# A change to a kernel

A Trainium2 kernel in raw Bass. Each change is traced through the code before it is run; then its result is given, and at the end why.

## The inputs

From the reference program:

~~~python
D_MODEL = 2048
BATCH = 1
SEQ = 256
DEPTH = 1
PLE_DIM = 256
EPS = 1e-6
SSM_EXPAND = 2
D_INNER = SSM_EXPAND * D_MODEL
SSM_HEAD_DIM = 64
SSM_HEADS = D_INNER // SSM_HEAD_DIM
SSM_GROUPS = 8
HEADS_PER_GROUP = SSM_HEADS // SSM_GROUPS
D_STATE = 128
CONV_WIDTH = 4
CHUNK = 128
CONV_DIM = D_INNER + 2 * SSM_GROUPS * D_STATE
D_POOL = D_MODEL
POOL_WINDOWS = (2, 4, 8, 16)
POOL_GROUPS = len(POOL_WINDOWS)
POOL_GROUP_DIM = D_POOL // POOL_GROUPS
D_FF = ((8 * D_MODEL // 3 + 255) // 256) * 256
IN_PROJ_DIM = D_INNER + CONV_DIM + SSM_HEADS + D_POOL + 2 * D_MODEL
kernel_name = "hybrid_ssd_pool_gated_block"
_drawn_inputs = setup_inputs
def setup_inputs(seed: int = 0) -> dict:
    key = jax.random.key(seed)
    ks = jax.random.split(key, 24)
    f32 = jnp.float32
    def nrm(k, shape, scale):
        return jax.random.normal(k, shape, f32) * scale
    def gain(k, shape):
        return 1.0 + 0.1 * jax.random.normal(k, shape, f32)
    dt0 = jnp.exp(jax.random.uniform(ks[5], (DEPTH, SSM_HEADS), f32, math.log(1e-3), math.log(1e-1)))
    dt_bias = dt0 + jnp.log(-jnp.expm1(-dt0))
    a_log = jnp.log(jax.random.uniform(ks[6], (DEPTH, SSM_HEADS), f32, 1.0, 16.0))
    return {
        "x": nrm(ks[0], (BATCH, SEQ, D_MODEL), 1.0),
        "p": nrm(ks[1], (DEPTH, BATCH, SEQ, PLE_DIM), 1.0),
        "w_in": nrm(ks[2], (DEPTH, D_MODEL, IN_PROJ_DIM), D_MODEL ** -0.5),
        "conv_w": nrm(ks[3], (DEPTH, CONV_WIDTH, CONV_DIM), CONV_WIDTH ** -0.5),
        "conv_b": nrm(ks[4], (DEPTH, CONV_DIM), 0.02),
        "dt_bias": dt_bias,
        "a_log": a_log,
        "d_skip": gain(ks[7], (DEPTH, SSM_HEADS)),
        "ssm_norm_g": gain(ks[8], (DEPTH, D_INNER)),
        "w_ssm_out": nrm(ks[9], (DEPTH, D_INNER, D_MODEL), D_INNER ** -0.5),
        "w_pool_grp": nrm(ks[10], (DEPTH, POOL_GROUPS, POOL_GROUP_DIM, POOL_GROUP_DIM), POOL_GROUP_DIM ** -0.5),
        "pool_scale": gain(ks[11], (DEPTH, D_POOL)),
        "w_pool_out": nrm(ks[12], (DEPTH, D_POOL, D_MODEL), D_POOL ** -0.5),
        "w_mix_out": nrm(ks[13], (DEPTH, D_MODEL, D_MODEL), D_MODEL ** -0.5),
        "g_pre_mix": gain(ks[14], (DEPTH, D_MODEL)),
        "g_post_mix": gain(ks[15], (DEPTH, D_MODEL)),
        "g_pre_ffn": gain(ks[16], (DEPTH, D_MODEL)),
        "g_post_ffn": gain(ks[17], (DEPTH, D_MODEL)),
        "w_ffn_in": nrm(ks[18], (DEPTH, D_MODEL, 2 * D_FF), D_MODEL ** -0.5),
        "w_ffn_out": nrm(ks[19], (DEPTH, D_FF, D_MODEL), D_FF ** -0.5),
        "w_ple_proj": nrm(ks[20], (DEPTH, PLE_DIM, D_MODEL), PLE_DIM ** -0.5),
        "w_ple_gate": nrm(ks[21], (DEPTH, D_MODEL, D_MODEL), D_MODEL ** -0.5),
    }
def setup_inputs(seed=0):
    import zlib
    import numpy as np
    out = dict(_drawn_inputs(seed))
    spreads = {}
    factors = {'conv_b': 3.431}
    for name, (base, spread) in spreads.items():
        noise = np.random.default_rng([zlib.crc32(name.encode()), seed]).standard_normal(out[name].shape)
        drawn = base * np.exp(spread * noise) if base else spread * noise
        out[name] = __import__('jax').numpy.asarray(drawn.astype(out[name].dtype))
    for name, factor in factors.items():
        out[name] = (out[name] * factor).astype(out[name].dtype)
    return out
~~~

## The kernel

This version passes the check below. Parts that the changes do not touch are left out, as marked.

~~~python
from contextlib import ExitStack
import numpy as np
import concourse.bass as bass
from concourse import mybir
from concourse.bass import ds
F32 = mybir.dt.float32
F32R = mybir.dt.float32r
ACT = mybir.ActivationFunctionType
ALU = mybir.AluOpType
AX = mybir.AxisListType
P = 128
T = 256
D = 2048
DI = 4096
GROUPS, HEADS, HD = 8, 8, 64
NH = GROUPS * HEADS
CH = 128
CONV = DI + 2 * GROUPS * CH
TAPS = 4
FF = 5632
PLE = 256
EPS = 1e-6
WINDOWS = (2, 4, 8, 16)
CW = 512
NB = CW // P
KB = D // P
NQ = D // CW
# ... lines 28 to 30 left out
RING = 4
Q_DT = 0
Q_BC = Q_DT + 1
Q_SSD = Q_BC + 4 * 2
Q_POOL = Q_SSD + GROUPS * 4
Q_PO = Q_POOL + 2 * 5
Q_SO = Q_PO + NQ * 4
Q_MIX = Q_SO + NQ * 6
Q_FF = Q_MIX + NQ * 2
NFF = FF // CW
Q_FO = Q_FF + NFF * 4
FO_UNITS = FF // (2 * P)
Q_PP = Q_FO + NQ * FO_UNITS // 4
Q_PG = Q_PP + 1
C_BC = 0
C_SSD = C_BC + 4
C_POOL = C_SSD + 2 * GROUPS
C_PO = C_POOL + 8
C_SO = C_PO + 2 * NQ
C_MIX = C_SO + 2 * NQ
C_FF = C_MIX + NQ
C_FO = C_FF + 2 * NFF
C_PP = C_FO + NQ
C_PG = C_PP + NQ
V_PRE_MIX, V_POST_MIX, V_PRE_FFN, V_POST_FFN, V_POOL, V_SSM = 0, KB, 2 * KB, 3 * KB, 4 * KB, 5 * KB
N_VECS = 5 * KB + DI // P
NCB = CONV // P
RMS_X, RMS_MIX, RMS_X1, RMS_F = range(4)
DT_STEPS = 12
CONV_STEPS = NB * TAPS
Y_STEPS = NB + 3
POOL_STEPS = NB + 3
class Chain:
    def __init__(self, engine, sem, done=0):
        self.engine, self.sem, self.start, self.n = engine, sem, done, 0
    def step(self, instruction):
        instruction.then_inc(self.sem, 1)
        self.n += 1
        return self.n
    def wait(self, n=None):
        self.engine.wait_ge(self.sem, self.start + (self.n if n is None else n))
def build(nc, x, p, w_in, conv_w, conv_b, dt_bias, a_log, d_skip, ssm_norm_g, w_ssm_out,
# ... lines 73 to 79 left out
    cum_dram = nc.dram_tensor("cum_scratch", (NH, T), F32, kind="Internal").ap()
    xT_dram = nc.dram_tensor("xT_scratch", (P, KB, T), F32, kind="Internal").ap()
    SBUF0 = (nc.sbuf_base + 63) // 64 * 64
    def place(name, shape, dt, kb):
        return nc.alloc_sbuf_tensor_at(name, [P] + shape, dt, offset=SBUF0 + int(kb * 1024)).ap()
# ... lines 85 to 99 left out
    decay = place("decay", [HEADS, T], F32, 112)
# ... lines 101 to 116 left out
    tok_cum = place("tok_cum", [2, NH], F32, 155.5)
# ... lines 118 to 160 left out
    with ctx:
        acc = [ctx.enter_context(nc.psum_tensor(f"acc{i}", [P, NB, T], F32)) for i in range(2)]
        bank4 = ctx.enter_context(nc.psum_tensor("bank4", [P, 512], F32))
        bank5 = ctx.enter_context(nc.psum_tensor("bank5", [P, 512], F32))
        pair = ctx.enter_context(nc.psum_tensor("pair", [P, NB, T], F32))
        def sem(name):
            return ctx.enter_context(nc.semaphore(name))
# ... lines 168 to 184 left out
        cb_done, cb_taken, bn_taken, b_ready = sem("cb_done"), sem("cb_taken"), sem("bn_taken"), sem("b_ready")
        end_ready, seg_ready, decay_ready, w_ready = sem("end_ready"), sem("seg_ready"), sem("decay_ready"), sem("w_ready")
        xtr_done, xdt_ready, xend_ready = sem("xtr_done"), sem("xdt_ready"), sem("xend_ready")
        state_done, state_ready, y_done = sem("state_done"), sem("state_ready"), sem("y_done")
# ... lines 189 to 200 left out
        def _(sp):
            def unit(q, k, src, cols=CW):
                u = 4 * q + k
                if not (isinstance(u, int) and u < RING):
                    sp.wait_ge(w_lo_done, u - RING + 1)
                dst = w_raw[:, k % RING, :, :].rearrange("p a n -> p (a n)")[:, 0:src.shape[1] * cols]
                sp.dma_start(dst.rearrange("p (k n) -> p k n", n=cols), src).then_inc(w_landed[k % RING], 16)
            def chunk(q, k0, w, col, blocks, row0=0, after=None):
                for k in range(blocks // 2):
                    r = row0 + 2 * P * k
                    unit(q, k0 + k, w[r:r + 2 * P, ds(col, CW)].rearrange("(k p) n -> p k n", p=P))
                    if after:
                        after(k)
            for j in range(NQ):
                sp.dma_start(x_in[:, :, ds(CW * j, CW)], x_rows[:, :, ds(CW * j, CW)]).then_inc(x_landed[j], 16)
            at = 0
            for v in (g_pre_mix, g_post_mix, g_pre_ffn, g_post_ffn, pool_scale, ssm_norm_g):
# ... lines 218 to 224 left out
            sp.dma_start(head_col[0:NH, 0:1], dt_bias[0].rearrange("(h a) -> h a", a=1)).then_inc(vec_landed, 16)
            sp.dma_start(head_col[0:NH, 1:2], a_log[0].rearrange("(h a) -> h a", a=1)).then_inc(vec_landed, 16)
            sp.dma_start(dsk_row[:, :], d_skip.to_broadcast([P, NH])).then_inc(vec_landed, 16)
            for k in range(4):
                unit(Q_DT, k, w_in[CW * k:CW * k + CW, DT0:DT0 + P].rearrange("(k p) n -> p k n", p=P), P)
            chunk(Q_BC, 0, w_in, XBC0 + DI, KB)
            with sp.Fori(1, 4) as c:
                chunk(Q_BC + 2 * c, 0, w_in, XBC0 + DI + CW * c, KB)
            def group(up, first):
                g, q = up - 1, Q_SSD - 4 + 4 * up
                chunk(q, 0, w_in, XBC0 - CW + CW * up, KB)
                def decays(k):
                    if k == 4:
                        if first:
                            sp.wait_ge(cum_stored, 16)
                        else:
                            sp.wait_ge(y_done, g)
                            sp.wait_ge(y_gated, g)
                        rows = cum_dram[ds(HEADS * g, HEADS), :]
                        sp.dma_start(decay[:, :, :], rows.unsqueeze(0).to_broadcast([P, HEADS, T])).then_inc(cum_landed, 16)
                        for half in range(2):
                            odd = rows.rearrange("(b h) t -> h b t", h=2)[half:half + 1, :, CH:T]
                            sp.dma_start(ecum[HD * half:HD * half + HD, :, :],
                                         odd.to_broadcast([HD, NB, CH])).then_inc(cum_landed, 16)
                chunk(q, 8, w_in, CW * up + (Z0 - CW), KB, after=decays)
            group(1, True)
# ... lines 251 to 258 left out
            def gated(q, gate_col, w, up, blocks):
                chunk(q, 0, w_in, gate_col - CW + CW * up, KB)
                chunk(q, 8, w, CW * up - CW, blocks)
# ... lines 262 to 289 left out
        def _(pool):
# ... lines 291 to 302 left out
            pool.affine_select(out=mask[:, :], in_=mask[:, :], compare_op=ALU.is_ge, fill=0.0, base=0,
                               pattern=[[1, CH]], channel_multiplier=-1).then_inc(consts, 1)
        N_CONSTS = 4 + sum(WINDOWS) + 2
        @block.tensor
        def _(pe):
            def mm(o, l, r, first, last=True):
                return nc.tensor.matmul(o, lhsT=l, rhs=r, start=first, stop=last, skip_group_check=True)
            def turn(o, i, rows=P):
                return nc.tensor.transpose(o, i, ident[0:rows, 0:rows])
            def unit_products(q, k0, k, blocks, hi, lo, accum, columns):
                s = (k0 + k) % RING
                for a in range(2):
                    b = 2 * k + a
                    for n in columns:
                        o = accum[:, n, :]
                        wh = w_hi[:, s, a, P * n:P * n + P]
                        wl = w_lo[:, s, a, P * n:P * n + P]
                        mm(o, wh, hi[:, b, :], b == 0 and n % 2 == 0, False)
                        mm(o, wh, lo[:, b, :], False, False)
                        last = mm(o, wl, hi[:, b, :], False, b == blocks - 1)
                return last
            def product(c, q, k0, blocks, hi, lo, accum, wait_for=None, after=None, halves=False):
                if not (isinstance(c, int) and c < 2):
                    pe.wait_ge(acc_taken, c - 1)
                units = blocks // 2
                for k in range(units):
                    if wait_for:
                        wait_for(k)
                    if not halves or k < units - RING:
                        pe.wait_ge(w_lo_done, 4 * q + k0 + k + 1)
                    elif k == units - RING:
                        for late in range(k, units):
                            pe.wait_ge(w_lo_done, 4 * q + k0 + late + 1)
                            last = unit_products(q, k0, late, blocks, hi, lo, accum, (0, 1))
                        last.then_inc(half_done, 1)
                    columns = (2, 3) if halves and k >= units - RING else range(NB)
                    unit_products(q, k0, k, blocks, hi, lo, accum, columns).then_inc(unit_used, 1)
                    if after:
                        after(k)
            def sum_squares(stage, j, sq, o):
                pe.wait_ge(sq_ready, NQ * stage + j + 1)
                for n in range(NB):
                    last = mm(o, mean_w[:, :], sq[:, j % 2, n, :], j == 0 and n == 0, j == NQ - 1 and n == NB - 1)
                last.then_inc(sq_used, 1)
# ... lines 347 to 377 left out
            def by_token(k):
                if k == 5:
                    pe.wait_ge(dt_steps, DT_STEPS)
                    for i, t in enumerate((dt_T, cum_T)):
                        for a in range(2):
                            last = turn(bank5[:, P * i + NH * a:P * i + NH * a + NH],
                                        t[0:NH, P * a:P * a + P], NH)
                    last.then_inc(tok_done, 1)
# ... lines 386 to 388 left out
            product(C_BC + 3, Q_BC + 6, 0, KB, h_hi, h_lo, acc[1])
            def scan_turns(p_):
                pe.wait_ge(conv_out, 5 + p_)
                pe.wait_ge(cb_taken, p_ + 1)
                pe.wait_ge(bn_taken, p_ + 1)
                for i, bank in enumerate((bank4, bank5)):
                    for n in range(NB):
                        last = turn(bank[:, P * n:P * n + P], xs[:, n, CH * i:CH * i + CH])
                last.then_inc(xtr_done, 1)
            def intra(p_, i):
                for r in range(HEADS):
                    half, n = r % 2, r // 2
                    last = mm(pair[HD * half:HD * half + HD, n, CH * i:CH * i + CH],
                              xdt[:, i, r, :], decay[:, r, CH * i:CH * i + CH], True)
                return last
            def scan_first(p_):
                pe.wait_ge(xdt_ready, 2 * p_ + 2)
                pe.wait_ge(w_ready, p_ + 1)
                intra(p_, 0)
                pe.wait_ge(xend_ready, p_ + 1)
                mm(bank4[:, :], bn[:, :], xend[:, :, :].rearrange("p h d -> p (h d)"), True).then_inc(state_done, 1)
            def scan_second(p_):
                intra(p_, 1)
                pe.wait_ge(state_ready, p_ + 1)
                for n in range(NB):
                    last = mm(bank5[:, CH * n:CH * n + CH], state[:, P * n:P * n + P],
                              bc[:, ds(GROUPS + p_, 1), CH:T].rearrange("p a t -> p (a t)"), True)
                last.then_inc(y_done, 1)
            def y_squares(p_):
                pe.wait_ge(ysum_ready, p_ + 1)
                mm(pair[:, 0, :], mean_w[:, :], ysum[:, :], True).then_inc(yss_done, 1)
            def bc_products(g, first):
                pe.wait_ge(b_ready, g + 1)
                if not first:
                    pe.wait_ge(state_ready, g)
                    pe.wait_ge(y_gated, g)
                for i in range(2):
                    tokens = slice(CH * i, CH * i + CH)
                    mm(bank4[:, tokens], b_own[:, tokens],
                       bc[:, ds(GROUPS + g, 1), tokens].rearrange("p a t -> p (a t)"), True)
                turn(bank5[:, 0:CH], b_own[:, 0:CH]).then_inc(cb_done, 1)
            def group(g, c, q, own, lag, srcs=None):
                p_ = g - 1
                def a_side(k):
                    if lag:
                        if k == 0:
                            scan_turns(p_)
                        if k == 2:
                            scan_first(p_)
                        if k == 4:
                            scan_second(p_)
                def b_side(k):
                    if lag and k == 1:
                        y_squares(p_)
                    if own and k == 4:
                        bc_products(g, not lag)
                product(c, q, 0, KB, h_hi, h_lo, acc[0], after=a_side)
                product(c + 1, q, 8, KB, h_hi, h_lo, acc[1], after=b_side)
            group(0, C_SSD, Q_SSD, True, False)
            with pe.Fori(1, GROUPS) as g:
                group(g, C_SSD + 2 * g, Q_SSD + 4 * g, True, True)
            for h in range(2):
                c, q = C_POOL + 4 * h, Q_POOL + 5 * h
                group(GROUPS, c, q, False, h == 0)
                for i in range(2):
                    product(c + 2 + i, q, 16 + 2 * i, NB, pool_hi[:, i], pool_lo[:, i], acc[i],
                            wait_for=lambda k: pe.wait_ge(fam["op_pool"][2], 2 * h + i + 1))
            def yp_quarter(k):
                pe.wait_ge(fam["op_yp"][2], k // 2 + 1)
# ... lines 458 to 475 left out
            def x1_squares(k):
                if k % 2:
                    sum_squares(RMS_X1, k // 2, sq1, bank5[:, 0:T])
                if k == 7:
                    pe.wait_ge(p_landed, 16)
                    for n in range(2):
                        for a in range(2):
                            last = turn(pair[:, n, P * a:P * a + P], p_in[:, a, P * n:P * n + P])
                    last.then_inc(pt_done, 1)
# ... lines 485 to 501 left out
            def rows_out(j):
                pe.wait_ge(o_ready, j + 1)
                if not (isinstance(j, int) and j == 0):
                    pe.wait_ge(rows_ready, j)
                for a in range(2):
                    for n in range(NB):
                        last = turn(pair[:, 2 * a:2 * a + 2, :].rearrange("p b t -> p (b t)")[:, P * n:P * n + P],
                                    o_T[:, n, P * a:P * a + P])
                last.then_inc(ot_done, 1)
# ... lines 511 to 522 left out
        def _(act):
            def f(o, i, fn=ACT.Copy, **kw):
                return nc.scalar.activation(o, i, fn, **kw)
            def hi_units(q, k0, n, after=None, cols=2 * CW):
                for k in range(k0, k0 + n):
                    u = 4 * q + k
                    act.wait_ge(w_landed[k % RING], 16 * (q + k // RING) + 16)
                    if not (isinstance(u, int) and u < RING):
                        act.wait_ge(unit_used, u - RING + 1)
                    src = w_raw[:, k % RING, :, :].rearrange("p a n -> p (a n)")[:, 0:cols]
                    dst = w_hi[:, k % RING, :, :].rearrange("p a n -> p (a n)")[:, 0:cols]
                    f(dst, src).then_inc(w_hi_done, 1)
                    if after:
                        after(k - k0)
            def hi_part(name, n, o, i):
                act.wait_ge(fam[name][0], n)
                f(o, i).then_inc(fam[name][1], 1)
            def summed(q, k_end):
                act.wait_ge(unit_used, 4 * q + k_end)
            def root(stage, o, mean, eps):
                act.wait_ge(sq_used, NQ * stage + NQ)
                f(o, mean, ACT.Sqrt, bias=eps).then_inc(std_ready, 1)
# ... lines 545 to 562 left out
            def conv_take(n, q, k_end, accum):
                summed(q, k_end)
                if not (isinstance(n, int) and n == 0):
                    act.wait_ge(conv_out, n)
                f(xraw[:, :, :], accum[:, :, :]).then_inc(acc_taken, 1)
            def conv_tanhs(n):
                act.wait_ge(conv_acc, CONV_STEPS * (n + 1))
                f(xraw[:, :, :], xs[:, :, :], ACT.Tanh).then_inc(conv_tanh, 1)
            def softplus(k):
                if k == 4:
                    act.wait_ge(dt_steps, 2)
                    f(dt_e[0:NH, :], dt_r[0:NH, :], ACT.Exp, scale=-1.0).then_inc(dt_exp, 1)
                if k == 5:
                    act.wait_ge(dt_steps, 3)
                    f(dt_ln[0:NH, :], dt_u[0:NH, :], ACT.Ln).then_inc(dt_log, 1)
                if k == 7:
                    act.wait_ge(dt_steps, DT_STEPS)
                    act.dma_start(cum_dram, cum_T[0:NH, :]).then_inc(cum_stored, 16)
            hi_units(Q_BC, 0, 8, after=softplus)
            for c in range(1, 4):
                def conv_before(k):
                    if k == 3:
                        conv_take(c - 1, Q_BC + 2 * c, 0, acc[(c - 1) % 2])
                    if k == 7:
                        conv_tanhs(c - 1)
                hi_units(Q_BC + 2 * c, 0, 8, after=conv_before)
            def scan_part(k, p_, q):
                if k == 0:
                    act.wait_ge(cb_done, p_ + 1)
                    f(bn[:, :], bank5[:, 0:CH]).then_inc(bn_taken, 1)
                if k == 1:
                    act.wait_ge(cum_landed, 48 * (p_ + 1))
                    act.wait_ge(seg_ready, p_ + 1)
                    f(to_end[:, :], to_end[:, :], ACT.Exp)
                    f(ecum[:, :, :], ecum[:, :, :], ACT.Exp)
                    f(decay[:, :, :], decay[:, :, :], ACT.Exp).then_inc(decay_ready, 1)
                if k == 3:
                    summed(q, 0)
                    f(zraw[:, :, :], acc[1][:, :, :])
                    f(ztanh[:, :, :], acc[1][:, :, :], ACT.Tanh, scale=0.5).then_inc(acc_taken, 1)
                if k == 6:
                    act.wait_ge(state_done, p_ + 1)
                    f(state[:, :], bank4[:, :]).then_inc(state_ready, 1)
                if k == 10:
                    act.wait_ge(y_gated, p_ + 1)
                    f(ztanh[:, :, :], yg[:, :, :], ACT.Square).then_inc(ysq_ready, 1)
                if k == 12:
                    act.wait_ge(yss_done, p_ + 1)
                    f(yrstd[:, :], pair[:, 0, :], ACT.Sqrt, bias=EPS).then_inc(ystd_ready, 1)
                if k == 15:
                    hi_part("op_y", p_ + 1, y_hi[:, ds(4 * p_, 4), :], yg[:, :, :])
            def group(g, lag):
                q = Q_SSD + 4 * g
                def at(k):
                    if lag:
                        scan_part(k, g - 1, q)
                    elif k == 3:
                        conv_take(3, q, 0, acc[1])
                    elif k == 7:
                        conv_tanhs(3)
                    if k == 8:
                        act.wait_ge(conv_out, 4)
                        if lag:
                            act.wait_ge(cb_done, g)
                        f(b_own[:, :], bc[:, ds(g, 1), :].rearrange("p a t -> p (a t)")).then_inc(b_ready, 1)
                    if k == 11:
                        conv_take(4 + g, q, 8, acc[0])
                    if k == 14:
                        conv_tanhs(4 + g)
                hi_units(q, 0, 16, after=at)
# ... lines 633 to 636 left out
            def yp_take(m, q, k_end, accum):
                summed(q, k_end)
                act.wait_ge(fam["op_pool"][2], 2 * (m // 2) + 2)
                if m % 2:
                    act.wait_ge(fam["op_yp"][2], m)
                for n in range(NB):
                    col = V_POOL + NB * m + n
                    last = f(uraw[:, n, :], accum[:, n, :], scale=vecs[:, col:col + 1])
                last.then_inc(acc_taken, 1)
                act.wait_ge(acc_taken, C_POOL + 4 * (m // 2) + 2 + m % 2 + 1)
                f(yp_hi[:, NB * m:NB * m + NB, :], uraw[:, :, :]).then_inc(fam["op_yp"][1], 1)
# ... lines 648 to 671 left out
            def gate_take(m, q):
                summed(q, 8)
                if not (isinstance(m, int) and m == 0):
                    act.wait_ge(merged, m)
                f(gate[:, :, :], acc[0][:, :, :], ACT.Tanh, scale=0.5).then_inc(acc_taken, 1)
            def prod_take(m, q):
                summed(q, 0)
                f(prod[:, :, :], acc[1][:, :, :]).then_inc(acc_taken, 1)
            def po(j, q, first):
                def at(k):
                    if first and k == 1:
                        yp_take(2, q, -2, acc[0])
                    if first and k == 4:
                        yp_take(3, q, 0, acc[1])
                    if not first and k == 3:
                        prod_take(j - 1, q)
                    if k == 11:
                        gate_take(j, q)
                hi_units(q, 0, 16, after=at)
# ... lines 691 to 693 left out
            def so(j, q, first):
                def at(k):
                    if k == 3:
                        prod_take(NQ + j - 1, q)
                    if k == 6 and not first:
                        hi_part("op_m", j, m_hi[:, ds(4 * (j - 1), 4), :], prod[:, :, :])
                    if k == 11:
                        gate_take(NQ + j, q)
                hi_units(q, 0, 24, after=at)
# ... lines 703 to 705 left out
            def post_take(stage, j, q, k_end, accum, squares, gain):
                summed(q, k_end)
                if j >= 2:
                    act.wait_ge(sq_used, NQ * stage + j - 1)
                f(squares[:, j % 2], accum[:, :, :], ACT.Square).then_inc(sq_ready, 1)
                for n in range(NB):
                    col = gain + NB * j + n
                    last = f(fg[:, NB * j + n, :], accum[:, n, :], scale=vecs[:, col:col + 1])
                last.then_inc(acc_taken, 1)
            for j in range(NQ):
                q = Q_MIX + 2 * j
                def at(k):
                    if j == 0 and k == 3:
                        prod_take(2 * NQ - 1, q)
                    if j == 0 and k == 6:
                        hi_part("op_m", NQ, m_hi[:, KB - NB:KB, :], prod[:, :, :])
                    if j > 0 and k == 3:
                        if j == 1:
                            act.wait_ge(fam["op_m"][2], NQ)
                        post_take(RMS_MIX, j - 1, q, 0, acc[(j - 1) % 2], sq1, V_POST_MIX)
                hi_units(q, 0, 8, after=at)
            def last_quarter(half, ready, count):
                act.wait_ge(ready, count)
                if half == 0:
                    act.wait_ge(sq_used, NQ * RMS_MIX + NQ - 2)
                blocks = slice(2 * half, 2 * half + 2)
                f(sq1[:, (NQ - 1) % 2, blocks], acc[1][:, blocks, :],
                  ACT.Square).then_inc((sq_half, sq_ready)[half], 1)
                for n in (2 * half, 2 * half + 1):
                    b = NB * (NQ - 1) + n
                    last = f(fg[:, b, :], acc[1][:, n, :], scale=vecs[:, V_POST_MIX + b:V_POST_MIX + b + 1])
                return last
# ... lines 738 to 741 left out
            def x1_operand(j):
                act.wait_ge(x1_ready, j + 1)
                if j >= 2:
                    act.wait_ge(fam["op_h"][2], NQ + j - 1)
                for n in range(NB):
                    b = NB * j + n
                    last = f(hf1[:, j % 2, n, :], xT[:, b, :], scale=vecs[:, V_PRE_FFN + b:V_PRE_FFN + b + 1])
                last.then_inc(fam["op_h"][0], 1)
                hi_part("op_h", NQ + j + 1, h_hi[:, 4 * j:4 * j + 4, :], hf1[:, j % 2])
            def x1_square(j):
                if j >= 2:
                    act.wait_ge(sq_used, NQ * RMS_X1 + j - 1)
                else:
                    act.wait_ge(sq_used, NQ * RMS_X1)
                f(sq1[:, j % 2], xT[:, NB * j:NB * j + NB, :], ACT.Square).then_inc(sq_ready, 1)
# ... lines 757 to 768 left out
            root(RMS_X1, rstd2[:, :], bank5[:, 0:T], EPS)
            def ff(j, k, q, lag):
                if lag and k == 6:
                    hi_part("op_ff", j, act_hi[:, ds(4 * (j - 1), 4), :], uff[:, :, :])
                if k == 12:
                    act.wait_ge(acc_taken, C_FF + 2 * j + 1)
                    f(tg[:, :, :], graw[:, :, :], ACT.Tanh, scale=0.5).then_inc(gtanh_ready, 1)
            def first_ff(k):
                k += 11
                ff(0, k, Q_FF, False)
                if k == 14:
                    act.wait_ge(pt_done, 1)
                    f(pf[:, :, :], pair[:, 0:2, :]).then_inc(fam["op_p"][0], 1)
                    hi_part("op_p", 1, p_hi[:, :, :], pf[:, :, :])
# ... lines 783 to 788 left out
                    def at(k):
                        if j == 0 and k < 8:
                            ff(NFF, k, q, True)
                        if j > 0 and k == 3:
                            if j == 1:
                                act.wait_ge(fam["op_ff"][2], NFF)
                            post_take(RMS_F, j - 1, q, FO_UNITS * i, acc[1 - i], sq_f, V_POST_FFN)
                    hi_units(q, FO_UNITS * i, FO_UNITS, after=at)
            def ple_take(c):
                summed(Q_PP, c + 1)
                f(ple[:, NB * c:NB * c + NB, :], acc[c % 2][:, :, :], scale=0.5).then_inc(acc_taken, 1)
            def x2_hi(j):
                hi_part("op_x2", j + 1, h_hi[:, 4 * j:4 * j + 4, :], xT[:, 4 * j:4 * j + 4, :])
# ... lines 802 to 813 left out
            def tgate_take(j, q):
                summed(q, 0)
                if j:
                    act.wait_ge(o_ready, j)
                f(tgate[:, :, :], acc[j % 2][:, :, :], ACT.Tanh, scale=0.5).then_inc(acc_taken, 1)
            def rows_take(j):
                act.wait_ge(ot_done, j + 1)
                f(o_rows[:, :, CW * j:CW * j + CW],
                  pair[:, :, :].rearrange("p (a b) t -> p a (b t)", a=2)).then_inc(rows_ready, 1)
            hi_units(Q_PG, 4, 4)
            for j in range(1, NQ):
                def at(k):
                    if k == 3:
                        tgate_take(j - 1, Q_PG + 2 * j)
                    if k == 7:
                        rows_take(j - 1)
# ... lines 830 to 838 left out
        def _(dve):
            v = nc.vector
            def lo_units(q, k0, n, after=None, cols=2 * CW):
                for k in range(k0, k0 + n):
                    dve.wait_ge(w_hi_done, 4 * q + k + 1)
                    raw, high, low = (t[:, k % RING, :, :].rearrange("p a n -> p (a n)")[:, 0:cols]
                                      for t in (w_raw, w_hi, w_lo))
                    v.tensor_tensor(low, raw, high.bitcast(F32), ALU.subtract).then_inc(w_lo_done, 1)
                    if after:
                        after(k - k0)
            def lo_part(name, n, o, i, high):
                dve.wait_ge(fam[name][1], n)
                v.tensor_tensor(o, i, high.bitcast(F32), ALU.subtract).then_inc(fam[name][2], 1)
            def inverse(stage, o):
                dve.wait_ge(std_ready, stage + 1)
                v.reciprocal(o, o).then_inc(rstd_ready, 1)
                dve.wait_ge(rstd_ready, stage + 1)
            def h_low(n0, j, hf):
                q4 = slice(NB * j, NB * j + NB)
                lo_part("op_h", n0 + j + 1, h_lo[:, q4, :], hf[:, j % 2], h_hi[:, q4, :])
# ... lines 859 to 880 left out
            H = slice(0, NH)
            def softplus(k):
# ... lines 883 to 890 left out
                if k == 5:
                    dve.wait_ge(dt_log, 1)
                    steps.step(v.tensor_scalar(dt_r[H, :], dt_u[H, :], -1.0, None, ALU.add))
                    steps.wait()
                    steps.step(v.tensor_tensor(dt_e[H, :], dt_e[H, :], dt_r[H, :], ALU.subtract))
                    steps.wait()
                    steps.step(v.reciprocal(dt_r[H, :], dt_u[H, :]))
# ... lines 898 to 906 left out
                    for i in range(2):
                        c = slice(CH * i, CH * i + CH)
                        steps.step(v.tensor_tensor_scan(cum_T[H, c], ones[H, 0:CH], dt_a[H, c], 0.0, ALU.mult, ALU.add))
                    assert steps.n == DT_STEPS
                if k == 7:
                    dve.wait_ge(tok_done, 1)
                    v.tensor_copy(tok_dt[:, :, :], bank5[:, 0:2 * NH].rearrange("p (c h) -> p c h", h=NH))
                    v.tensor_copy(tok_cum[:, :, :],
                                  bank5[:, 2 * NH:4 * NH].rearrange("p (c h) -> p c h", h=NH)).then_inc(tok_ready, 1)
            lo_units(Q_BC, 0, 8, after=softplus)
            def conv_blocks(n, c, block0, pair_):
                if pair_ == 0:
                    dve.wait_ge(acc_taken, c + 1)
                chain = Chain(dve, conv_acc, CONV_STEPS * n + 8 * pair_)
                col = lambda tap, b: cwb[:, ds(NCB * tap + block0 + b, 1)]
                for t in range(TAPS):
                    for b in (2 * pair_, 2 * pair_ + 1):
# ... lines 924 to 929 left out
                                                              xs[:, b, t:T], ALU.mult, ALU.add))
                assert chain.n == CONV_STEPS // 2
            def conv_end(n, o):
                dve.wait_ge(conv_tanh, n + 1)
                v.scalar_tensor_tensor(o, xraw[:, :, :], 1.0, xs[:, :, :], ALU.add, ALU.mult).then_inc(conv_out, 1)
            def conv_bc(n, k):
                if k == 3 or k == 4:
                    conv_blocks(n, C_BC + n, DI // P + NB * n, k - 3)
                if k == 7:
                    conv_end(n, bc[:, ds(NB * n, NB), :])
            with dve.Fori(1, 4) as c:
                lo_units(Q_BC + 2 * c, 0, 8, after=lambda k: conv_bc(c - 1, k))
            def scan_part(k, p_, z_chunk):
                heads = ds(HEADS * p_, HEADS)
                if k == 0:
                    dve.wait_ge(cb_done, p_ + 1)
                    v.tensor_tensor(cbm[:, :, :], bank4[:, 0:2 * CH].rearrange("p (c t) -> p c t", t=CH),
                                    mask[:, :].unsqueeze(1).to_broadcast([P, 2, CH]), ALU.mult).then_inc(cb_taken, 1)
                    dve.wait_ge(cum_landed, 48 * (p_ + 1))
                    v.tensor_tensor(to_end[:, :], decay[:, :, CH - 1], tok_cum[:, 0, heads],
                                    ALU.subtract).then_inc(end_ready, 1)
                    for i in (1, 0):
                        if i == 0:
                            dve.wait_ge(end_ready, p_ + 1)
                        for r in range(HEADS):
                            seg = decay[:, r, CH * i:CH * i + CH]
                            last = v.tensor_scalar(seg, seg, tok_cum[:, i, ds(HEADS * p_ + r, 1)], 0.0,
                                                   ALU.subtract, ALU.min)
                    last.then_inc(seg_ready, 1)
                if k == 2:
                    dve.wait_ge(decay_ready, p_ + 1)
                    dve.wait_ge(cb_taken, p_ + 1)
                    both = cbm[:, :, :].rearrange("p c t -> p (c t)").unsqueeze(1).to_broadcast([P, HEADS, T])
                    v.tensor_tensor(decay[:, :, :], decay[:, :, :], both, ALU.mult).then_inc(w_ready, 1)
                if k == 3:
                    dve.wait_ge(xtr_done, p_ + 1)
                    for i, bank in enumerate((bank4, bank5)):
                        v.tensor_tensor(xdt[:, i, :, :], bank[:, :].rearrange("p (h d) -> p h d", d=HD),
                                        tok_dt[:, i, heads].unsqueeze(2).to_broadcast([P, HEADS, HD]),
                                        ALU.mult).then_inc(xdt_ready, 1)
                    dve.wait_ge(xdt_ready, 2 * p_ + 1)
                    v.tensor_tensor(xend[:, :, :], xdt[:, 0, :, :], to_end[:, :].unsqueeze(2).to_broadcast([P, HEADS, HD]),
                                    ALU.mult).then_inc(xend_ready, 1)
                chain = Chain(dve, y_steps, Y_STEPS * p_)
                if k == 5:
                    dve.wait_ge(acc_taken, z_chunk + 1)
                    chain.step(v.scalar_tensor_tensor(zraw[:, :, :], ztanh[:, :, :], 1.0, zraw[:, :, :], ALU.add, ALU.mult))
                if k == 8:
                    chain.n = 1
                    chain.wait()
                    dve.wait_ge(y_done, p_ + 1)
                    for n in range(NB):
                        chain.step(v.scalar_tensor_tensor(yg[:, n, :], xs[:, n, :], skip[:, ds(NB * p_ + n, 1)],
                                                          pair[:, n, :], ALU.mult, ALU.add))
                    chain.step(v.tensor_tensor(ztanh[:, :, 0:CH], bank5[:, :].rearrange("p (b t) -> p b t", t=CH),
                                               ecum[:, :, :], ALU.mult))
                    chain.wait()
                    chain.step(v.tensor_tensor(yg[:, :, CH:T], yg[:, :, CH:T], ztanh[:, :, 0:CH], ALU.add))
                    assert chain.n == Y_STEPS
                if k == 9:
                    dve.wait_ge(y_steps, Y_STEPS * (p_ + 1))
                    v.tensor_tensor(yg[:, :, :], yg[:, :, :], zraw[:, :, :], ALU.mult).then_inc(y_gated, 1)
                if k == 10:
                    dve.wait_ge(ysq_ready, p_ + 1)
                    v.tensor_reduce(ysum[:, :], ztanh[:, :, :].rearrange("p b t -> p t b"), axis=AX.X,
                                    op=ALU.add).then_inc(ysum_ready, 1)
                if k == 12:
                    dve.wait_ge(ystd_ready, p_ + 1)
                    v.reciprocal(yrstd[:, :], yrstd[:, :]).then_inc(yrstd_ready, 1)
                if k == 14:
                    dve.wait_ge(yrstd_ready, p_ + 1)
                    for n in range(NB):
                        last = v.scalar_tensor_tensor(yg[:, n, :], yg[:, n, :], vecs[:, ds(V_SSM + NB * p_ + n, 1)],
                                                      yrstd[:, :], ALU.mult, ALU.mult)
                    last.then_inc(fam["op_y"][0], 1)
                if k == 15:
                    four = ds(NB * p_, NB)
                    lo_part("op_y", p_ + 1, y_lo[:, four, :], yg[:, :, :], y_hi[:, four, :])
            def group(g, lag):
                def at(k):
                    if lag:
                        scan_part(k, g - 1, C_SSD + 2 * g - 1)
                    else:
                        conv_bc(3, k)
                    if k == 11 or k == 13:
                        conv_blocks(4 + g, C_SSD + 2 * g, NB * g, (k - 11) // 2)
                    if k == 15:
                        conv_end(4 + g, xs[:, :, :])
                lo_units(Q_SSD + 4 * g, 0, 16, after=at)
# ... lines 1019 to 1022 left out
            def windows(m, c):
# ... lines 1024 to 1031 left out
                chain.wait()
                chain.step(v.tensor_tensor(ptmp[:, :, :], csum[:, :, 16:16 + T], csum[:, :, 16 - w:16 - w + T], ALU.subtract))
                chain.wait()
                chain.step(v.scalar_tensor_tensor(ptmp[:, :, 16:T], ptmp[:, :, 16:T], 1.0 / w, uraw[:, :, 16:T],
                                                  ALU.mult, ALU.subtract))
                chain.step(v.tensor_tensor(ptmp[:, :, 0:16], ptmp[:, :, 0:16],
                                           inv_n[:, m, :].unsqueeze(1).to_broadcast([P, NB, 16]), ALU.mult))
                chain.wait()
                v.tensor_tensor(ptmp[:, :, 0:16], ptmp[:, :, 0:16], uraw[:, :, 0:16],
                                ALU.subtract).then_inc(fam["op_pool"][0], 1)
                assert chain.n == POOL_STEPS
            def yp_low(m):
                q4 = slice(NB * m, NB * m + NB)
                lo_part("op_yp", m + 1, yp_lo[:, q4, :], uraw[:, :, :], yp_hi[:, q4, :])
            for h in range(2):
                c, q = C_POOL + 4 * h, Q_POOL + 5 * h
                def at(k):
                    if h == 0:
                        scan_part(k, GROUPS - 1, C_POOL - 1)
                    else:
                        if k == 2:
                            yp_low(0)
                        if k == 5:
                            yp_low(1)
                    if h == 0 and k == 11:
                        dve.wait_ge(ysum_ready, GROUPS)
                        v.memset(csum[:, :, 0:16], 0.0).then_inc(pool_steps, 1)
                    if k == 13:
                        windows(2 * h, c)
                lo_units(q, 0, 16, after=at)
                lo_part("op_pool", 2 * h + 1, pool_lo[:, 0], ptmp[:, :, :], pool_hi[:, 0])
                lo_units(q, 16, 4)
                windows(2 * h + 1, c + 1)
                lo_part("op_pool", 2 * h + 2, pool_lo[:, 1], ptmp[:, :, :], pool_hi[:, 1])
            def merge(m, j, own):
                dve.wait_ge(acc_taken, C_PO + 2 * m + 2)
                dst = prod[:, :, :] if own else mpool[:, ds(NB * j, NB), :]
                v.scalar_tensor_tensor(dst, gate[:, :, :], 1.0, prod[:, :, :], ALU.add, ALU.mult).then_inc(merged, 1)
                if own:
                    dve.wait_ge(merged, m + 1)
                    v.tensor_tensor(dst, dst, mpool[:, ds(NB * j, NB), :], ALU.add).then_inc(fam["op_m"][0], 1)
            def m_low(j):
                four = ds(NB * j, NB)
                lo_part("op_m", j + 1, m_lo[:, four, :], prod[:, :, :], m_hi[:, four, :])
            def po(j, q, first):
                def at(k):
                    if first and k == 2:
                        yp_low(2)
                    if first and k == 5:
                        yp_low(3)
                    if not first and k == 4:
                        merge(j - 1, j - 1, False)
                lo_units(q, 0, 16, after=at)
# ... lines 1085 to 1087 left out
            def so(j, q, first):
                def at(k):
                    if k == 4:
                        if first:
                            merge(NQ - 1, NQ - 1, False)
                        else:
                            merge(NQ + j - 1, j - 1, True)
                    if k == 6 and not first:
                        m_low(j - 1)
                lo_units(q, 0, 24, after=at)
# ... lines 1098 to 1100 left out
            def last_merge(k):
                if k == 4:
                    merge(2 * NQ - 1, NQ - 1, True)
                if k == 6:
                    m_low(NQ - 1)
# ... lines 1106 to 1108 left out
            def residual(n, x_, rstd, ready):
                r = rstd.unsqueeze(1).to_broadcast([P, NB, T])
                def scaled(j):
                    four = fg[:, NB * j:NB * j + NB, :]
                    v.tensor_tensor(four, four, r, ALU.mult).then_inc(res_steps, 1)
                def added(j):
                    dve.wait_ge(res_steps, NQ * n + j + 1)
                    four = xT[:, NB * j:NB * j + NB, :]
                    v.tensor_tensor(four, x_[:, NB * j:NB * j + NB, :], fg[:, NB * j:NB * j + NB, :],
                                    ALU.add).then_inc(ready, 1)
                return scaled, added
            lo_units(Q_FF, 0, 2)
            inverse(RMS_MIX, rstd1[:, :])
# ... lines 1122 to 1134 left out
            lo_units(Q_FF, 6, 2)
            def ff(j, k, lag):
                by_token = rstd2[:, :].unsqueeze(1).to_broadcast([P, NB, T])
                if lag and k == 3:
                    dve.wait_ge(unit_used, 4 * (Q_FF + 4 * j))
                    v.tensor_tensor(uff[:, :, :], acc[1][:, :, :], by_token, ALU.mult).then_inc(acc_taken, 1)
                if lag and k == 4:
                    dve.wait_ge(acc_taken, C_FF + 2 * j)
                    dve.wait_ge(gg_ready, j)
                    v.tensor_tensor(uff[:, :, :], uff[:, :, :], graw[:, :, :], ALU.mult).then_inc(fam["op_ff"][0], 1)
                if lag and k == 6:
                    four = ds(NB * (j - 1), NB)
                    lo_part("op_ff", j, act_lo[:, four, :], uff[:, :, :], act_hi[:, four, :])
                if k == 11:
# ... lines 1149 to 1156 left out
            def first_ff(k):
                if k + 8 == 11:
                    inverse(RMS_X1, rstd2[:, :])
                ff(0, k + 8, False)
                if k + 8 == 15:
                    lo_part("op_p", 1, p_lo[:, :, :], pf[:, :, :], p_hi[:, :, :])
# ... lines 1163 to 1168 left out
            def x2_lo(j):
                four = slice(NB * j, NB * j + NB)
                lo_part("op_x2", j + 1, h_lo[:, four, :], xT[:, four, :], h_hi[:, four, :])
# ... lines 1172 to 1188 left out
            def output(j):
                four = slice(NB * j, NB * j + NB)
                dve.wait_ge(acc_taken, C_PG + j + 1)
                if j:
                    dve.wait_ge(ot_done, j)
                v.scalar_tensor_tensor(o_T[:, :, :], tgate[:, :, :], 1.0, ple[:, four, :],
                                       ALU.add, ALU.mult).then_inc(o_steps, 1)
                dve.wait_ge(o_steps, j + 1)
                v.tensor_tensor(o_T[:, :, :], o_T[:, :, :], xT[:, four, :], ALU.add).then_inc(o_ready, 1)
# ... lines 1198 to 1212 left out
_INS = ["x", "p", "w_in", "conv_w", "conv_b", "dt_bias", "a_log", "d_skip", "ssm_norm_g", "w_ssm_out",
        "w_pool_grp", "pool_scale", "w_pool_out", "w_mix_out", "g_pre_mix", "g_post_mix",
        "g_pre_ffn", "g_post_ffn", "w_ffn_in", "w_ffn_out", "w_ple_proj", "w_ple_gate"]
def kernel(**inputs):
# ... lines 1217 to 1222 left out
    for name in _INS:
        a = _np.ascontiguousarray(inputs[name])
        arrays[f"in_{name}_dram"] = a
        args.append(nc.dram_tensor(f"in_{name}_dram", a.shape, _mybir.dt.from_np(a.dtype), kind="ExternalInput").ap())
    args.append(nc.dram_tensor("out_dram", (1, T, D), F32, kind="ExternalOutput").ap())
# ... lines 1228 to 1231 left out
~~~

## The check

Each version is built for the chip and then run in the instruction-level simulator with its race detector on. The run must end, and the outputs must be finite and agree with the reference within bounds. A version can fail by a data race, a semaphore race, a deadlock, NaN or inf, wrong values, a read of memory that it has not written, or a refusal by the build. The simulator fills memory that was never written with NaN and refuses most reads of bytes that still belong to an earlier tile.

## Change 1, to the kernel above

~~~diff
--- before.py
+++ after.py
@@ -234,7 +234,7 @@
                 g, q = up - 1, Q_SSD - 4 + 4 * up
                 chunk(q, 0, w_in, XBC0 - CW + CW * up, KB)
                 def decays(k):
-                    if k == 4:
+                    if k == 6:
                         if first:
                             sp.wait_ge(cum_stored, 16)
                         else:
@@ -431,17 +431,17 @@
                 p_ = g - 1
                 def a_side(k):
                     if lag:
-                        if k == 0:
-                            scan_turns(p_)
-                        if k == 2:
+                        if k == 3:
                             scan_first(p_)
-                        if k == 4:
+                        if k == 5:
                             scan_second(p_)
                 def b_side(k):
-                    if lag and k == 1:
+                    if lag and k == 3:
                         y_squares(p_)
                     if own and k == 4:
                         bc_products(g, not lag)
+                if lag:
+                    scan_turns(p_)
                 product(c, q, 0, KB, h_hi, h_lo, acc[0], after=a_side)
                 product(c + 1, q, 8, KB, h_hi, h_lo, acc[1], after=b_side)
             group(0, C_SSD, Q_SSD, True, False)
@@ -590,7 +590,7 @@
                 if k == 0:
                     act.wait_ge(cb_done, p_ + 1)
                     f(bn[:, :], bank5[:, 0:CH]).then_inc(bn_taken, 1)
-                if k == 1:
+                if k == 2:
                     act.wait_ge(cum_landed, 48 * (p_ + 1))
                     act.wait_ge(seg_ready, p_ + 1)
                     f(to_end[:, :], to_end[:, :], ACT.Exp)
@@ -600,13 +600,13 @@
                     summed(q, 0)
                     f(zraw[:, :, :], acc[1][:, :, :])
                     f(ztanh[:, :, :], acc[1][:, :, :], ACT.Tanh, scale=0.5).then_inc(acc_taken, 1)
-                if k == 6:
+                if k == 7:
                     act.wait_ge(state_done, p_ + 1)
                     f(state[:, :], bank4[:, :]).then_inc(state_ready, 1)
-                if k == 10:
+                if k == 11:
                     act.wait_ge(y_gated, p_ + 1)
                     f(ztanh[:, :, :], yg[:, :, :], ACT.Square).then_inc(ysq_ready, 1)
-                if k == 12:
+                if k == 14:
                     act.wait_ge(yss_done, p_ + 1)
                     f(yrstd[:, :], pair[:, 0, :], ACT.Sqrt, bias=EPS).then_inc(ystd_ready, 1)
                 if k == 15:
@@ -939,6 +939,12 @@
                     conv_end(n, bc[:, ds(NB * n, NB), :])
             with dve.Fori(1, 4) as c:
                 lo_units(Q_BC + 2 * c, 0, 8, after=lambda k: conv_bc(c - 1, k))
+            def segments(p_, i):
+                for r in range(HEADS):
+                    seg = decay[:, r, CH * i:CH * i + CH]
+                    last = v.tensor_scalar(seg, seg, tok_cum[:, i, ds(HEADS * p_ + r, 1)], 0.0,
+                                           ALU.subtract, ALU.min)
+                return last
             def scan_part(k, p_, z_chunk):
                 heads = ds(HEADS * p_, HEADS)
                 if k == 0:
@@ -948,25 +954,22 @@
                     dve.wait_ge(cum_landed, 48 * (p_ + 1))
                     v.tensor_tensor(to_end[:, :], decay[:, :, CH - 1], tok_cum[:, 0, heads],
                                     ALU.subtract).then_inc(end_ready, 1)
-                    for i in (1, 0):
-                        if i == 0:
-                            dve.wait_ge(end_ready, p_ + 1)
-                        for r in range(HEADS):
-                            seg = decay[:, r, CH * i:CH * i + CH]
-                            last = v.tensor_scalar(seg, seg, tok_cum[:, i, ds(HEADS * p_ + r, 1)], 0.0,
-                                                   ALU.subtract, ALU.min)
-                    last.then_inc(seg_ready, 1)
-                if k == 2:
+                    segments(p_, 1)
+                if k == 1:
+                    dve.wait_ge(end_ready, p_ + 1)
+                    segments(p_, 0).then_inc(seg_ready, 1)
+                if k == 3:
                     dve.wait_ge(decay_ready, p_ + 1)
                     dve.wait_ge(cb_taken, p_ + 1)
                     both = cbm[:, :, :].rearrange("p c t -> p (c t)").unsqueeze(1).to_broadcast([P, HEADS, T])
                     v.tensor_tensor(decay[:, :, :], decay[:, :, :], both, ALU.mult).then_inc(w_ready, 1)
-                if k == 3:
+                if k == 2:
                     dve.wait_ge(xtr_done, p_ + 1)
                     for i, bank in enumerate((bank4, bank5)):
                         v.tensor_tensor(xdt[:, i, :, :], bank[:, :].rearrange("p (h d) -> p h d", d=HD),
                                         tok_dt[:, i, heads].unsqueeze(2).to_broadcast([P, HEADS, HD]),
                                         ALU.mult).then_inc(xdt_ready, 1)
+                if k == 3:
                     dve.wait_ge(xdt_ready, 2 * p_ + 1)
                     v.tensor_tensor(xend[:, :, :], xdt[:, 0, :, :], to_end[:, :].unsqueeze(2).to_broadcast([P, HEADS, HD]),
                                     ALU.mult).then_inc(xend_ready, 1)
@@ -974,7 +977,7 @@
                 if k == 5:
                     dve.wait_ge(acc_taken, z_chunk + 1)
                     chain.step(v.scalar_tensor_tensor(zraw[:, :, :], ztanh[:, :, :], 1.0, zraw[:, :, :], ALU.add, ALU.mult))
-                if k == 8:
+                if k == 9:
                     chain.n = 1
                     chain.wait()
                     dve.wait_ge(y_done, p_ + 1)
@@ -986,17 +989,16 @@
                     chain.wait()
                     chain.step(v.tensor_tensor(yg[:, :, CH:T], yg[:, :, CH:T], ztanh[:, :, 0:CH], ALU.add))
                     assert chain.n == Y_STEPS
-                if k == 9:
+                if k == 10:
                     dve.wait_ge(y_steps, Y_STEPS * (p_ + 1))
                     v.tensor_tensor(yg[:, :, :], yg[:, :, :], zraw[:, :, :], ALU.mult).then_inc(y_gated, 1)
-                if k == 10:
+                if k == 12:
                     dve.wait_ge(ysq_ready, p_ + 1)
                     v.tensor_reduce(ysum[:, :], ztanh[:, :, :].rearrange("p b t -> p t b"), axis=AX.X,
                                     op=ALU.add).then_inc(ysum_ready, 1)
-                if k == 12:
+                if k == 14:
                     dve.wait_ge(ystd_ready, p_ + 1)
                     v.reciprocal(yrstd[:, :], yrstd[:, :]).then_inc(yrstd_ready, 1)
-                if k == 14:
                     dve.wait_ge(yrstd_ready, p_ + 1)
                     for n in range(NB):
                         last = v.scalar_tensor_tensor(yg[:, n, :], yg[:, n, :], vecs[:, ds(V_SSM + NB * p_ + n, 1)],
@@ -1053,7 +1055,7 @@
                             yp_low(0)
                         if k == 5:
                             yp_low(1)
-                    if h == 0 and k == 11:
+                    if h == 0 and k == 12:
                         dve.wait_ge(ysum_ready, GROUPS)
                         v.memset(csum[:, :, 0:16], 0.0).then_inc(pool_steps, 1)
                     if k == 13:
~~~

### Trace

**Step 1. Hunks in order.**
- SP `decays`: the trigger moves from `k == 4` to `k == 6` of the second chunk, unit 14 of the group. Touches `decay`, `ecum`, `cum_landed`.
- PE `group`: `scan_turns` moves from after unit 0 to before the first product. `scan_first` moves 2 to 3, `scan_second` 4 to 5, `y_squares` from unit 9 to 11. Touches `bank4`, `bank5`, `pair`.
- ACT `scan_part`: exps 1 to 2, `state` 6 to 7, Square 10 to 11, Sqrt 12 to 14.
- DVE: new helper `segments`. Second-half segments stay at 0, first-half ones go to 1.
- DVE: `w_ready` 2 to 3, `xdt` 3 to 2, `xend` stays at 3.
- DVE: y sum 8 to 9, gating 9 to 10, `ysum` 10 to 12, reciprocal 12 to 14 together with the scaling.
- DVE pool: `csum` memset 11 to 12.

**Step 2. The ring that bounds all placements.** Let U = 4q. SP unit k waits `w_lo_done` >= U+k-3. ACT unit k waits `unit_used` >= U+k-3, so PE must have finished unit k-4. DVE follows ACT, and PE unit k waits for DVE unit k. PE raises `unit_used` before its `after(k)` hook. A hook after PE unit k may therefore wait for ACT or DVE work placed up to index k+4.

**Step 3. SP.** Can the later `decays` block the ring? Unit 14 is issued first, then SP waits `y_done` >= g and `y_gated` >= g. `y_gated` comes from DVE index 10, and units 11 to 14 are already issued. No needed unit is held back. Does the DMA overwrite bytes still in use? `intra` reads `decay` before `y_done`; DVE reads `ecum` before `y_gated`. For up=1 it waits `cum_stored`, as before. Three DMAs of 16 give 48 per group, and the next three are issued only after `y_gated`, which follows the DVE wait for the previous 48 and, through `decay_ready`, the ACT one. No increment from a later group can satisfy an earlier wait.

**Step 4. `scan_turns` before unit 0: a deadlock?** For g=1, p_=0: `conv_out` >= 5 comes from `conv_end` at index 15 of group 0; `cb_taken` >= 1 from DVE index 0; `bn_taken` >= 1 from ACT index 0. ACT unit 0 needs `unit_used` >= U-3, and PE has already finished the earlier group's units. DVE increments `cb_taken` before it waits for `cum_landed`. None needs PE unit 0 of this group. For g=7 the numbers are 11, 7, 7, and in the pool 12, 8, 8, with the same order. Bank safety: bank4 is released by `cb_taken`, bank5 by `bn_taken`. These are the waits that separate PE writes from DVE and ACT reads, as the Trainium skill's PSUM page requires per bank and quadrant. Closed.

**Step 5. DVE indices 0 to 3 against ACT 2.** At 0, `to_end` reads `decay[:, :, 127]`; `segments(p_, 1)` writes columns 128 to 255, disjoint. At 1, `dve.wait_ge(end_ready, p_ + 1)` precedes `segments(p_, 0)`, which overwrites column 127. `seg_ready` sits only on the last first-half instruction; does it cover the second half? The Trainium skill gives the VectorE queue as strict FIFO, so the increment on the last first-half instruction covers the earlier second-half ones. The previous form likewise incremented once, after both halves. ACT 2 waits `seg_ready`, made after DVE unit 1, which needs only ACT unit 1. No cycle.

DVE 2 waits `xtr_done`, produced by step 4. DVE 3 waits `decay_ready` from ACT 2. Unit 3 needs `unit_used` >= U, already met. `xend` reads `to_end` after that same `decay_ready`, because the `w_ready` block stands above it; it also waits `xdt_ready` >= 2p_+1. Old `xdt` and `xend` readers finished before the previous `y_done`, which DVE waited for at index 9.

**Step 6. PE after units 3 and 5.** `scan_first` waits `xdt_ready` 2p_+2, `w_ready`, `xend_ready`: all at DVE index 3 or less. Its write of `bank4` follows both `xdt` reads. Its write of `pair` must follow the old ACT Sqrt read: ACT index 14 precedes ACT 0 of this group, whose `bn_taken` PE waited for.

`scan_second` after unit 5 waits `state_ready` from ACT 7. ACT unit 7 needs `unit_used` >= U+4, and PE has given U+6. ACT 7 waits `state_done`, given after unit 3. SP unit 7 needs `w_lo_done` >= U+4. Closed.

**Step 7. The y path.** DVE 9 waits `y_done`; unit 9 needs `unit_used` >= U+6, which unit 5 supplies before its hook. `chain.n = 1`, then four steps, one product and one add: 1+4+1+1 = 7 = `Y_STEPS`. For p_=6 the base is 42, and the gate waits 49. DVE 10 gates. ACT 11 waits `y_gated`; the scan part runs before `conv_take`, so DVE 11's `conv_blocks` wait on `acc_taken` is fed after DVE 10. `conv_blocks` writes to `xs` come at 11 and 13, after the `xs` reads at 9; its remaining lines are partly left out.

DVE 12 waits `ysq_ready` from ACT 11. PE waits after unit 11 for `ysum_ready`: DVE unit 12 needs `unit_used` >= U+9 and has U+12. `y_squares` writes `pair[:, 0, :]` after DVE's reads at 9.

ACT 14 waits `yss_done`, given after unit 11; unit 14 needs U+11. DVE 14 then waits `ystd_ready`, takes the reciprocal, and keeps `dve.wait_ge(yrstd_ready, p_ + 1)` before using `yrstd`. DVE's `conv_blocks` at 13 precedes that and feeds ACT 14's `conv_tanhs`. ACT 15 takes `op_y` after DVE 14. No cycle.

**Step 8. Next-group reuse.** `ztanh` is rewritten at ACT 3; its last reader, the reduce at DVE 12, precedes `ysum_ready`, `yss_done` and ACT 14. `zraw` is last read before `y_gated`, which ACT 11 waited for. `bc_products` at unit 12 still waits `state_ready` and `y_gated` before writing bank4 and bank5; these come from ACT 7 and DVE 10, reachable. `b_ready` comes at ACT 8.

**Step 9. Pool phase, h=0.** `at` runs `scan_part` first, so the reduce at 12 precedes the memset's wait `ysum_ready` >= 8. Had it stayed at 11 it would have waited on its own later instruction; the move avoids that. `windows` at 13 now runs before DVE has waited for `ystd_ready`; earlier it came after. This would matter only if `csum` or `ptmp` shared bytes with `ysum` or `yrstd`. The `place` offsets and part of `windows` are left out, so this stays open. ACT's pool lines are left out too. The `ztanh` read is still closed by `ysum_ready`.

**Step 10. Weighing.** Every moved wait has its producer within the ring's four-unit reach, and every buffer handover in print keeps a semaphore. The riskiest access is `scan_turns` writing both banks before unit 0, closed by `pe.wait_ge(cb_taken, p_ + 1)` and `pe.wait_ge(bn_taken, p_ + 1)`. The residual doubt is an unseen overlay in the pool phase, which would appear as a data race. A pass is forecast.

Verdict before the run: it passes the check (chance of passing: 83 in 100).

### Result

The version passed the check.

## Why change 1 passed

A near version deadlocked:

~~~text
DeadlockException: Deadlock detected!
simulate(): machine quiescent with 45 timeline(s) still parked — deadlock:
  core 0 I-10986: parked on SemWait { wait: SyncWait { sync_type: semaphore, id: 177, ant_name: Some("yss_done"), wait_mode: sem_ge_imm, wait_value: Some(8), wait_reg: None }, receive_overhead_ns: 8 }
  core 0 I-13307: parked on SemWait { wait: SyncWait { sync_type: semaphore, id: 176, ant_name: Some("ysum_ready"), wait_mode: sem_ge_imm, wait_value: Some(8), wait_reg: None }, receive_overhead_ns: 7 }
[cut]
~~~

From that version to this one:

~~~diff
--- before.py
+++ after.py
@@ -1056,5 +1056,5 @@
                         if k == 5:
                             yp_low(1)
-                    if h == 0 and k == 11:
+                    if h == 0 and k == 12:
                         dve.wait_ge(ysum_ready, GROUPS)
                         v.memset(csum[:, :, 0:16], 0.0).then_inc(pool_steps, 1)
~~~

The place most easily broken is the pool phase with `h == 0`. The change moves the `ysum` reduce, which increments `ysum_ready`, from DVE index 10 to 12. The memset of `csum` stands on the same in-order DVE queue and waits `dve.wait_ge(ysum_ready, GROUPS)`, that is 8.

The rule comes from the code: the eighth increment is the reduce for `p_ = 7`, so the wait must be issued after it. With `if h == 0 and k == 12:`, `at` calls `scan_part` first, so the reduce is issued before the wait.

The near version kept `k == 11`. There the DVE parks one index before the only instruction that can raise the count from 7 to 8. PE's `y_squares`, after unit 11, waits for the same 8, so `yss_done` also stays at 7 and ACT parks at index 14. The message prints both waits with value 8: `yss_done` fits ACT, while I-13307 on `ysum_ready` is likely the DVE or PE, as no engine is named.

In the kernel before the change the reduce at 10 preceded the memset at 11. The other moved waits find their producers within the four-unit ring reach.

On a chip. No chip run of this version is shown, and a pass in the simulator leaves that open.

The trace in hindsight. The forecast was right. Step 9 decided it: "Had it stayed at 11 it would have waited on its own later instruction" is what the near version's run shows, though step 10 named `scan_turns` as the riskiest access instead. The ring offsets, the 7 `Y_STEPS`, base 42 and gate 49, and the counts 11, 7, 7 and 12, 8, 8 recount correctly. Step 9 left open whether `csum` or `ptmp` shares bytes with `ysum` or `yrstd`, because offsets and part of `windows` are left out; the pass settles that for the simulator only. Step 7 leaned on the partly left-out `conv_blocks`.

To carry over. When an increment is moved later on an in-order engine queue, find every wait on that semaphore on the same queue, including those in the last-phase code outside the edited function, and check that each is still issued after the increment that meets it.
